# A change to a kernel

A Trainium2 kernel in Tile for eight cores. Each change is traced through the code before it is run; then its result is given, and at the end why.

## The inputs

From the reference program:

~~~python
D_MODEL = 2048
BATCH = 1
SEQ = 512
DEPTH = 1
CHUNK = 64
Q_BLOCK = 2 * CHUNK
MIX_WIDTH = D_MODEL
ATTN_WIDTH = MIX_WIDTH // 2
ATTN_HEADS = 8
ATTN_HEAD_DIM = ATTN_WIDTH // ATTN_HEADS
LRU_WIDTH = MIX_WIDTH - ATTN_WIDTH
LRU_BLOCKS = 8
LRU_BLOCK_DIM = LRU_WIDTH // LRU_BLOCKS
CONV_WIDTH = 4
LRU_C = 8.0
OFF_Q = 0
OFF_K = OFF_Q + ATTN_WIDTH
OFF_V = OFF_K + ATTN_WIDTH
OFF_F = OFF_V + ATTN_WIDTH
OFF_LX = OFF_F + ATTN_HEADS
OFF_LY = OFF_LX + LRU_WIDTH
IN_COLS = OFF_LY + LRU_WIDTH
PEER_HEADS = 8
PEER_N_KEYS = 128
PEER_N_EXPERTS = PEER_N_KEYS * PEER_N_KEYS
PEER_QUERY_DIM = 256
PEER_HALF = PEER_QUERY_DIM // 2
PEER_TOPK = 16
PEER_TOKEN_BLOCK = 128
N_ADA = 6
EPS = 1e-6
kernel_name = 'hymba_fox_rglru_peer_adaln'
_drawn_inputs = setup_float32
def setup_float32(seed: int = 0) -> dict:
    key = jax.random.key(0)
    ks = jax.random.split(key, 26)
    f32 = jnp.float32
    L, D = DEPTH, D_MODEL
    def nrm(k, shape, scale):
        return jax.random.normal(k, shape, f32) * scale
    a0 = jax.random.uniform(ks[12], (L, LRU_WIDTH), f32, 0.9, 0.999) ** (1.0 / LRU_C)
    return {
        'x': nrm(ks[0], (BATCH, SEQ, D), 1.0),
        'c': nrm(ks[1], (BATCH, D), 1.0),
        'w_ada': nrm(ks[2], (L, D, N_ADA * D), 0.5 * D ** -0.5),
        'b_ada': nrm(ks[3], (L, N_ADA * D), 0.01),
        'g_mix': 1.0 + nrm(ks[4], (L, D), 0.05),
        'w_in': nrm(ks[5], (L, D, IN_COLS), D ** -0.5),
        'b_f': jax.random.uniform(ks[6], (L, ATTN_HEADS), f32, 1.0, 4.0),
        'conv_w': nrm(ks[7], (L, CONV_WIDTH, LRU_WIDTH), CONV_WIDTH ** -0.5),
        'conv_b': nrm(ks[8], (L, LRU_WIDTH), 0.01),
        'lru_w_a': nrm(ks[9], (L, LRU_BLOCKS, LRU_BLOCK_DIM, LRU_BLOCK_DIM), LRU_BLOCK_DIM ** -0.5),
        'lru_b_a': nrm(ks[10], (L, LRU_WIDTH), 0.01),
        'lru_w_x': nrm(ks[11], (L, LRU_BLOCKS, LRU_BLOCK_DIM, LRU_BLOCK_DIM), LRU_BLOCK_DIM ** -0.5),
        'lru_b_x': nrm(ks[13], (L, LRU_WIDTH), 0.01),
        'lru_lambda': jnp.log(a0) - jnp.log1p(-a0),
        'g_attn_out': 1.0 + nrm(ks[14], (L, ATTN_WIDTH), 0.05),
        'g_lru_out': 1.0 + nrm(ks[15], (L, LRU_WIDTH), 0.05),
        'w_out': nrm(ks[16], (L, MIX_WIDTH, D), MIX_WIDTH ** -0.5),
        'g_ffn': 1.0 + nrm(ks[17], (L, D), 0.05),
        'peer_w_q': nrm(ks[18], (L, D, PEER_HEADS * PEER_QUERY_DIM), D ** -0.5),
        'peer_k1': nrm(ks[19], (L, PEER_HEADS, PEER_N_KEYS, PEER_HALF), PEER_HALF ** -0.5),
        'peer_k2': nrm(ks[20], (L, PEER_HEADS, PEER_N_KEYS, PEER_HALF), PEER_HALF ** -0.5),
        'peer_u': nrm(ks[21], (L, PEER_N_EXPERTS, D), D ** -0.5),
        'peer_v': nrm(ks[22], (L, PEER_N_EXPERTS, D), 1.0),
        'g_final': 1.0 + nrm(ks[23], (D,), 0.05),
    }
def setup_float32(seed=0):
    import zlib
    import numpy as np
    out = dict(_drawn_inputs(seed))
    spreads = {}
    factors = {'conv_b': 3.893,
     'lru_b_a': 39.652,
     'lru_b_x': 8.0,
     'g_attn_out': 2.847,
     'g_lru_out': 2.672}
    for name, (base, spread) in spreads.items():
        noise = np.random.default_rng([zlib.crc32(name.encode()), seed]).standard_normal(out[name].shape)
        drawn = base * np.exp(spread * noise) if base else spread * noise
        out[name] = __import__('jax').numpy.asarray(drawn.astype(out[name].dtype))
    for name, factor in factors.items():
        out[name] = (out[name] * factor).astype(out[name].dtype)
    return out
def setup_inputs():
    return {k: jnp.asarray(v).astype(jnp.bfloat16) for k, v in setup_float32(0).items()}
~~~

## The kernel

This version passes the check below.

~~~python
import numpy as np
import concourse.bass as bass
import concourse.tile as tile
from concourse import mybir
F32 = mybir.dt.float32
BF = mybir.dt.bfloat16
U32 = mybir.dt.uint32
ALU = mybir.AluOpType
ACT = mybir.ActivationFunctionType
AX = mybir.AxisListType
GROUPS = [list(range(8))]
A8 = ("core_a", "core_b", "hbm")
EPS = 1e-6
NEG = -1.0e30
def input_shard_spec():
    return {
        "conv_w": (None, None, A8),
        "conv_b": (None, A8),
        "lru_w_a": (None, A8, None, None),
        "lru_b_a": (None, A8),
        "lru_w_x": (None, A8, None, None),
        "lru_b_x": (None, A8),
        "lru_lambda": (None, A8),
        "g_attn_out": (None, A8),
        "g_lru_out": (None, A8),
        "w_out": (None, None, A8),
        "peer_w_q": (None, None, A8),
        "peer_k1": (None, A8, None, None),
        "peer_k2": (None, A8, None, None),
        "peer_u": (None, A8, None),
        "peer_v": (None, A8, None),
    }
def _consts():
    p = np.arange(128)
    ident = np.eye(128, dtype=np.float32)
    ones = np.ones((128, 128), np.float32)
    mask = np.where(p[None, :] <= p[:, None], 0.0, NEG).astype(np.float32)
    bs = (p[:, None] % 32 == p[None, :] % 32).astype(np.float32)
    return np.concatenate([ident, ones, mask, bs], 1)
def _consts_bf():
    import ml_dtypes
    p = np.arange(128)
    ident = np.eye(128)
    iota = np.tile(p[None, :], (128, 1)).astype(np.float64)
    m = np.arange(32)
    sela = (p[:, None] % 16 == m[None, :]).astype(np.float64)
    ones = np.ones((128, 32))
    tri = p[:, None] <= p[None, :]
    return np.concatenate([ident, iota, sela, ones, tri, np.ones((128, 128))], 1).astype(ml_dtypes.bfloat16)
def _band():
    import ml_dtypes
    x = np.arange(960)
    return (x[:, None] - 448 == np.arange(64)[None, :]).astype(ml_dtypes.bfloat16)
def kernel(tc, ins, outs):
    nc = tc.nc
    x, c, w_ada, b_ada = ins["x"], ins["c"], ins["w_ada"], ins["b_ada"]
    out = outs[0]
    V, S, G, P = nc.vector, nc.scalar, nc.gpsimd, nc.tensor
    pid = nc.partition_id()
    cf_d = nc.inline_tensor(_consts(), "cf")
    cb_d = nc.inline_tensor(_consts_bf(), "cb")
    band_d = nc.inline_tensor(_band(), "band")
    from contextlib import ExitStack
    with ExitStack() as es:
        cp = es.enter_context(tc.sbuf_pool(name="const", bufs=1))
        blk = es.enter_context(tc.sbuf_pool(name="blk", bufs=13))
        big = es.enter_context(tc.sbuf_pool(name="big", bufs=1))
        es2 = ExitStack()
        wk = es2.enter_context(tc.sbuf_pool(name="wk", bufs=2))
        tf = es2.enter_context(tc.sbuf_pool(name="tf", bufs=11))
        th = es2.enter_context(tc.sbuf_pool(name="th", bufs=11))
        ps = es.enter_context(tc.psum_pool(name="ps", bufs=8))
        def bank(shape=(128, 512), dt=F32):
            t = ps.tile(list(shape), dt, tag="b", name="pb")
            return t
        def blkt(shape, dt=BF):
            return blk.tile(shape, dt, tag="blk", name="blk")
        cf = cp.tile([128, 512], F32, name="cf")
        cb = cp.tile([128, 576], BF, name="cb")
        c_r = cp.tile([16, 128], BF, name="c_r")
        nc.sync.dma_start(out=c_r[:], in_=c[0, :].rearrange("(k p) -> k p", p=128))
        nc.sync.dma_start(out=cb[:], in_=cb_d[:, :])
        identf, onesf = cf[:, 0:128], cf[:, 128:256]
        maskf, bsf = cf[:, 256:384], cf[:, 384:512]
        identb, iotab, sela = cb[:, 0:128], cb[:, 128:256], cb[:, 256:288]
        onesb, trib, allb = cb[:, 288:320], cb[:, 320:448], cb[:, 448:576]
        vr = cp.tile([16, 128], BF, name="vr")
        for h in range(2):
            nc.scalar.dma_start(out=vr[6 * h:6 * h + 6, :],
                              in_=b_ada[0, :].rearrange("(j d) -> j d", j=6)[:, bass.ds(pid * 256 + 128 * h, 128)])
        for n, name in ((12, "g_mix"), (14, "g_ffn")):
            for h in range(2):
                nc.scalar.dma_start(out=vr[n + h:n + h + 1, :], in_=ins[name][0:1, bass.ds(pid * 256 + 128 * h, 128)])
        wada_v = w_ada[0, :, :].rearrange("(k p) (j d) -> p k j d", p=128, j=6)
        def load_ada(j):
            t0 = blkt([128, 8, 256])
            t1 = blkt([128, 8, 256])
            for h, t in ((0, t0), (1, t1)):
                nc.sync.dma_start(out=t[:], in_=wada_v[:, 8 * h:8 * h + 8, j, bass.ds(pid * 256, 256)])
            return t0, t1
        def load_x(i):
            t = blkt([128, 2048])
            nc.sync.dma_start(out=t[:], in_=x[0, 128 * i:128 * i + 128, :])
            xt.append(t)
        xt = []
        ada = {}
        ada[1] = load_ada(1)
        load_x(0)
        ada[0] = load_ada(0)
        brow = cp.tile([128, 256], BF, name="brow")
        nc.sync.dma_start(out=brow[:], in_=b_ada[0:1, bass.ds(pid * 256 + 5 * 2048, 256)].to_broadcast([128, 256]))
        for i in range(1, 4):
            load_x(i)
        nc.sync.dma_start(out=cf[:], in_=cf_d[:, :])
        win = big.tile([128, 16, 641], BF, name="win", tag="S1")
        w_in = ins["w_in"][0, :, :].rearrange("(k p) n -> p k n", p=128)
        def load_win(o, d, n):
            nc.sync.dma_start(out=win[:, :, d:d + n], in_=w_in[:, :, bass.ds(pid * n + o, n)])
        load_win(3080, 256, 128)
        def colload(name, src, n=1):
            t = cp.tile([128, n], BF, name=name + "_b")
            with nc.allow_non_contiguous_dma("small"):
                nc.sync.dma_start(out=t[:], in_=src)
            f = cp.tile([128, n], F32, name=name)
            G.tensor_copy(f[:], t[:])
            return f
        def vec(n):
            return ins[n][0, :].rearrange("(p o) -> p o", o=1)
        lam = colload("lam", vec("lru_lambda"))
        cw = colload("cw", ins["conv_w"][0, :, :].rearrange("i c -> c i"), 4)
        cbv = colload("cbv", vec("conv_b"))
        lba = colload("lba", vec("lru_b_a"))
        lbx = colload("lbx", vec("lru_b_x"))
        lwa = cp.tile([128, 128], BF, name="lwa")
        nc.sync.dma_start(out=lwa[:], in_=ins["lru_w_a"][0, 0, :, :])
        lwx = cp.tile([128, 128], BF, name="lwx")
        nc.sync.dma_start(out=lwx[:], in_=ins["lru_w_x"][0, 0, :, :])
        load_win(4104, 384, 128)
        load_win(2048, 512, 128)
        with nc.allow_non_contiguous_dma("f column"):
            load_win(3072, 640, 1)
        bf8 = cp.tile([1, 1], BF, name="bf8")
        nc.sync.dma_start(out=bf8[:], in_=ins["b_f"][0:1, bass.ds(pid, 1)])
        bf8f = cp.tile([1, 1], F32, name="bf8f")
        G.tensor_copy(bf8f[:], bf8[:])
        load_win(0, 0, 128)
        load_win(1024, 128, 128)
        gat = colload("gat", vec("g_attn_out"))
        glr = colload("glr", vec("g_lru_out"))
        R = big.tile([128, 6, 2048], BF, name="R")
        uT = {}
        PEU = (1, 2, 4, 5, 6, 7)
        def load_u(e):
            if e >= 16:
                return
            src = ins["peer_u"][0, 128 * e:128 * e + 128, :]
            if e in PEU:
                nc.sync.dma_start(out=R[:, e % 4, :], in_=src)
                return
            for a in range(4):
                nc.sync.dma_start(out=R[32 * a:32 * a + 32, e % 4, :].rearrange("p (g f) -> p g f", g=4),
                                  in_=src[:, 512 * a:512 * a + 512].rearrange("(g i) f -> i g f", g=4))
        def block(e):
            if e not in uT:
                uT[e] = blkt([128, 16, 128])
            return uT[e]
        def permute(e, q):
            S.copy(block(e)[:, 4 * q:4 * q + 4, :].rearrange("p m (r j) -> p m r j", r=8),
                   R[:, e % 4, :].rearrange("p (r m j) -> p m r j", r=8, m=16)[:, 4 * q:4 * q + 4])
            if q == 3:
                load_u(e + 4)
        def transpose_q(e, q):
            pb = bank([128, 512], BF)
            for k in range(4):
                P.transpose(pb[:, 128 * k:128 * k + 128], uT[e][:, 4 * q + k, :], identb)
            S.copy(uT[e][:, 4 * q:4 * q + 4, :].rearrange("p k e -> p (k e)"), pb[:])
        fills = [(e, g) for e in range(16) if e not in PEU for g in range(4)]
        def fill(n):
            for _ in range(n):
                e, g = fills.pop(0)
                V.transpose(block(e)[:, :, 32 * g:32 * g + 32],
                            R[:, e % 4, 512 * g:512 * g + 512].rearrange("p (r m j) -> p m r j", r=2, m=16))
                if g == 3:
                    load_u(e + 4)
        for j in (2, 4, 3, 5):
            ada[j] = load_ada(j)
        wo = [blkt([128, 8, 256]) for _ in range(2)]
        for h in range(2):
            nc.sync.dma_start(out=wo[h][:], in_=ins["w_out"][0, :, :].rearrange("(k p) n -> p k n", p=128)[:, 8 * h:8 * h + 8, :])
        for e in range(4):
            load_u(e)
        xs = big.tile([128, 4, 256], BF, name="xs")
        nc.sync.dma_start(out=xs[:], in_=x[0, :, :].rearrange("(i p) d -> p i d", p=128)[:, :, bass.ds(pid * 256, 256)])
        wq = [R[:, 4 + h, :].rearrange("p (k n) -> p k n", k=8) for h in range(2)]
        for h in range(2):
            for r in range(8):
                nc.sync.dma_start(out=wq[h][16 * r:16 * r + 16], in_=ins["peer_w_q"][0, :, :].rearrange("(r m j) n -> r j m n", r=8, m=16)[r, :, 8 * h:8 * h + 8, :])
        kks = cp.tile([128, 2, 128], BF, name="kks")
        nc.sync.dma_start(out=kks[:, 0, :], in_=ins["peer_k1"][0, 0, :, :])
        nc.sync.dma_start(out=kks[:, 1, :], in_=ins["peer_k2"][0, 0, :, :])
        selt = cp.tile([128, 4, 64], BF, name="selt")
        nc.sync.dma_start(out=selt[:], in_=band_d[bass.ds(448 - pid * 64, 512), :].rearrange("(i p) t -> p i t", p=128))
        gfr = cp.tile([128, 512], BF, name="gfr")
        for q in range(4):
            nc.sync.dma_start(out=gfr[32 * q:32 * q + 32, :], in_=ins["g_final"][512 * q:512 * q + 512].rearrange("(o f) -> o f", o=1).to_broadcast([32, 512]))
        ms = tc.manual_schedule(engines={mybir.EngineType.PE, mybir.EngineType.Activation, mybir.EngineType.DVE})
        ms.__enter__()
        eps_c = cp.tile([128, 1], F32, name="eps_c")
        V.memset(eps_c[:], EPS)
        def rsqrt_mean(dst, src, n):
            S.activation(dst, src, ACT.Ln, scale=1.0 / n, bias=eps_c[:])
            S.activation(dst, dst, ACT.Exp, scale=-0.5)
        def hilo(src, w, name, pool=None):
            t = (pool or wk).tile([128, 2, w], BF, name=name)
            V.tensor_copy(t[:, 0, :], src)
            V.tensor_sub(t[:, 1, :], src, t[:, 0, :])
            return t
        def spread(out, hl, i, rhs, start=True, stop=True):
            for b in range(2):
                P.matmul(out, lhsT=hl[:, b, i:i + 1].to_broadcast([128, 128]), rhs=rhs,
                         start=start and b == 0, stop=stop and b == 1)
        def allgather(dst, src, pat="R p f -> S p R f"):
            with tc.collective(replica_groups=GROUPS, shared_outs=[dst], sems=1) as cc:
                (rc,) = cc.sems
                inc = cc.remote_dma_broadcast_einops(dst, src, remote_sem=rc, repeat=pat)
                cc.wait_inc(rc, inc, acquire=[dst])
        def alltoall(dst, src, pat):
            with tc.collective(replica_groups=GROUPS, shared_outs=[dst], sems=1) as cc:
                (rc,) = cc.sems
                inc = cc.remote_dma_broadcast_einops(dst, src, remote_sem=rc, rearrange=pat)
                cc.wait_inc(rc, inc, acquire=[dst])
        pc0 = bank([128, 16], BF)
        P.transpose(pc0[:], c_r[:], identb[0:16, 0:16])
        pvr = bank([128, 16], BF)
        P.transpose(pvr[:], vr[:], identb[0:16, 0:16])
        bcol = cp.tile([128, 16], F32, name="bcol")
        scf = cp.tile([128, 16], F32, name="scf")
        sct = cp.tile([128, 16], F32, name="sct")
        scb = cp.tile([128, 16], BF, name="scb")
        V.tensor_copy(scf[:], pc0[:])
        S.activation(sct[:], scf[:], ACT.Tanh, scale=0.5)
        V.tensor_scalar(sct[:], sct[:], 1.0, 0.5, ALU.add, ALU.mult)
        V.tensor_mul(scb[:], sct[:], scf[:])
        S.preload_act_table_set("natural_log_exp_and_others")
        def mod_mm(j):
            pm = bank([128, 256])
            for k in range(16):
                P.matmul(pm[:], lhsT=scb[:, k:k + 1].to_broadcast([128, 128]), rhs=ada[j][k // 8][:, k % 8, :], start=(k == 0), stop=(k == 15))
            return pm
        def mod_col(j):
            pm = bank([128, 2])
            for h in range(2):
                for k in range(16):
                    P.matmul(pm[:, h:h + 1], lhsT=ada[j][k // 8][:, k % 8, 128 * h:128 * h + 128], rhs=scb[:, k:k + 1],
                             start=(k == 0), stop=(k == 15))
            return pm
        def mod_shift(dst, pm, j):
            V.tensor_tensor(dst, pm[:], bcol[:, j:12:6], ALU.add)
        def mod_scale(dst, pm, j, g):
            mod_shift(dst, pm, j)
            V.scalar_tensor_tensor(dst, dst, 1.0, bcol[:, g:g + 2], ALU.add, ALU.mult)
        m1 = cp.tile([128, 4], F32, name="m1")
        V.tensor_copy(bcol[:], pvr[:])
        mod_scale(m1[:, 0:2], mod_col(1), 1, 12)
        mod_shift(m1[:, 2:4], mod_col(0), 0)
        g1 = cp.tile([128, 8, 4], F32, name="g1")
        allgather(g1[:], m1[:])
        ssx = cp.tile([128, 4, 2], F32, name="ssx")
        rsx = cp.tile([128, 4], F32, name="rsx")
        htt = big.tile([128, 16, 512], BF, name="htt", tag="S2")
        ht = [htt[:, k, :] for k in range(16)]
        def x_stat(i, c):
            junk = big.tile([128, 2048], BF, name="junk", tag="S3")
            r = rsx[:, i:i + 1]
            S.activation(junk[:, 0:c], xt[i][:, 0:c], ACT.Square, accum_out=ssx[:, i, 0:1])
            if c < 2048:
                V.scalar_tensor_tensor(junk[:, c:], xt[i][:, c:], 1.0, xt[i][:, c:], ALU.mult, ALU.mult, accum_out=ssx[:, i, 1:2])
                V.tensor_scalar(ssx[:, i, 1:2], ssx[:, i, 1:2], 1.0 / 2048, EPS, ALU.mult, ALU.add)
            S.activation(r, ssx[:, i, 0:1], ACT.Ln, scale=1.0 / 2048, bias=ssx[:, i, 1:2] if c < 2048 else eps_c[:])
            S.activation(r, r, ACT.Exp, scale=-0.5)
        def x_scale(i):
            V.tensor_scalar(xt[i][:], xt[i][:], rsx[:, i:i + 1], None, ALU.mult)
        def x_tr(i, engines):
            for h in range(2):
                pb = bank([128, 8, 128], BF)
                for k in range(8):
                    P.transpose(pb[:, k, :], xt[i][:, 1024 * h + 128 * k:1024 * h + 128 * k + 128], identb)
                (V.tensor_copy if engines[h] == "V" else S.copy)(htt[:, 8 * h:8 * h + 8, 128 * i:128 * i + 128], pb[:])
        x_stat(0, 2048)
        x_stat(1, 2048)
        x_scale(0)
        x_stat(2, 1536)
        x_scale(1)
        x_tr(0, "VV")
        x_stat(3, 1408)
        x_scale(2)
        x_tr(1, "VA")
        x_scale(3)
        x_tr(2, "VA")
        x_tr(3, "VA")
        for k in range(16):
            ga, gb = g1[:, k // 2, k % 2:k % 2 + 1], g1[:, k // 2, 2 + k % 2:3 + k % 2]
            if k % 3 == 2:
                S.activation(ht[k], ht[k], ACT.Identity, scale=ga, bias=gb)
            else:
                V.tensor_scalar(ht[k], ht[k], ga, gb, ALU.mult, ALU.add)
        sp = cp.tile([128, 4], F32, name="sp")
        S.activation(sp[:, 0:1], lam[:], ACT.Abs)
        S.activation(sp[:, 0:1], sp[:, 0:1], ACT.Exp, scale=-1.0)
        S.activation(sp[:, 0:1], sp[:, 0:1], ACT.Ln, bias=1.0)
        V.tensor_scalar(sp[:, 1:2], lam[:], -1.0, 0.0, ALU.mult, ALU.max)
        V.tensor_add(sp[:, 0:1], sp[:, 0:1], sp[:, 1:2])
        V.tensor_scalar(sp[:, 2:3], sp[:, 0:1], 4.0, None, ALU.mult)
        V.tensor_scalar(sp[:, 3:4], sp[:, 0:1], -4.0, None, ALU.mult)
        hb = cp.tile([128, 2], F32, name="hb")
        V.tensor_scalar(hb[:, 0:1], lba[:], 0.5, None, ALU.mult)
        V.tensor_scalar(hb[:, 1:2], lbx[:], 0.5, None, ALU.mult)
        def proj(d):
            pb = bank()
            for k in range(16):
                P.matmul(pb[:], lhsT=win[:, k, d:d + 128], rhs=ht[k], start=(k == 0), stop=(k == 15))
            return pb
        def ftile(name):
            return tf.tile([128, 512], F32, name=name, tag="f")
        def htile(name):
            return th.tile([128, 512], BF, name=name, tag="h")
        msg = big.tile([128, 2, 520], BF, name="msg")
        lx = ftile("lx")
        S.copy(lx[:], proj(256)[:])
        xc = ftile("xc")
        V.tensor_scalar(xc[:], lx[:], cw[:, 3:4], cbv[:], ALU.mult, ALU.add)
        for s in range(1, 4):
            V.scalar_tensor_tensor(xc[:, s:512], lx[:, 0:512 - s], cw[:, 3 - s:4 - s], xc[:, s:512], ALU.mult, ALU.add)
        xcb = htile("xcb")
        S.copy(xcb[:], xc[:])
        gl = ftile("gl")
        S.activation(gl[:], proj(384)[:], ACT.Gelu_apprx_tanh)
        pr_ = bank()
        P.matmul(pr_[:], lhsT=lwa[:], rhs=xcb[:], start=True, stop=True)
        pi_ = bank()
        P.matmul(pi_[:], lhsT=lwx[:], rhs=xcb[:], start=True, stop=True)
        thr, thi, tz = ftile("thr"), ftile("thi"), ftile("tz")
        S.activation(thr[:], pr_[:], ACT.Tanh, scale=0.5, bias=hb[:, 0:1])
        S.activation(tz[:], thr[:], ACT.Tanh, scale=sp[:, 2:3], bias=sp[:, 2:3])
        S.activation(thi[:], pi_[:], ACT.Tanh, scale=0.5, bias=hb[:, 1:2])
        S.preload_act_table_set("natural_log_exp_and_others")
        aa = ftile("aa")
        S.activation(aa[:], thr[:], ACT.Exp, scale=sp[:, 3:4], bias=sp[:, 3:4])
        V.scalar_tensor_tensor(thi[:], thi[:], 1.0, xc[:], ALU.add, ALU.mult)
        V.tensor_mul(thr[:], aa[:], aa[:])
        V.scalar_tensor_tensor(tz[:], thr[:], 1.0, tz[:], ALU.add, ALU.mult)
        V.tensor_scalar(tz[:], tz[:], 1e-30, None, ALU.max)
        S.activation(tz[:], tz[:], ACT.Ln)
        S.activation(tz[:], tz[:], ACT.Exp, scale=0.5)
        bfb = bank([128, 1])
        P.matmul(bfb[:], lhsT=onesf[0:1, :], rhs=bf8f[:], start=True, stop=True)
        bfc = cp.tile([128, 1], F32, name="bfc")
        V.tensor_copy(bfc[:], bfb[:])
        vn = th.tile([128, 4, 128], BF, name="vn", tag="h")
        fc = wk.tile([128, 4], F32, name="fc", bufs=1)
        for i in range(4):
            pb = bank([128, 129])
            for k in range(16):
                P.matmul(pb[:], lhsT=htt[:, k, 128 * i:128 * i + 128], rhs=win[:, k, 512:641], start=(k == 0), stop=(k == 15))
            S.copy(vn[:, i, :], pb[:, 0:128])
            V.tensor_scalar(fc[:, i:i + 1], pb[:, 128:129], bfc[:], None, ALU.add)
        fa = wk.tile([128, 4], F32, name="fa", bufs=1)
        S.activation(fa[:], fc[:], ACT.Abs)
        S.activation(fa[:], fa[:], ACT.Exp, scale=-1.0)
        S.activation(fa[:], fa[:], ACT.Ln, bias=1.0)
        fm = wk.tile([128, 4], F32, name="fm", bufs=1)
        V.tensor_scalar(fm[:], fc[:], 0.0, None, ALU.min)
        nlf = wk.tile([128, 4], F32, name="nlf", bufs=1)
        V.tensor_sub(nlf[:], fa[:], fm[:])
        nls = wk.tile([128, 3], F32, name="nls", bufs=1)
        V.tensor_copy(nls[:, 0:1], nlf[:, 0:1])
        for i in range(2):
            V.tensor_add(nls[:, i + 1:i + 2], nls[:, i:i + 1], nlf[:, i + 1:i + 2])
        nlh = hilo(nlf[:], 4, "nlh")
        nsh = hilo(nls[:], 3, "nsh")
        V.scalar_tensor_tensor(tz[:], tz[:], 0.5, thi[:], ALU.mult, ALU.mult)
        hh = ftile("hh")
        V.tensor_tensor_scan(hh[:], aa[:], tz[:], 0.0, ALU.mult, ALU.add)
        V.tensor_mul(hh[:], hh[:], gl[:])
        sql = htile("sql")
        V.tensor_scalar(msg[:, :, 256:512], hh[:].rearrange("p (u t) -> p u t", u=2), glr[:], None, ALU.mult)
        qT, kT = htile("qT"), htile("kT")
        pq = proj(0)
        S.mul(qT[:], pq[:], 128 ** -0.5)
        S.activation(sql[:], hh[:], ACT.Square)
        pcum = bank()
        for i in range(4):
            spread(pcum[:, 128 * i:128 * i + 128], nlh, i, trib, stop=(i == 0))
            if i:
                spread(pcum[:, 128 * i:128 * i + 128], nsh, i - 1, allb, start=False)
        ncum, ncd = ftile("ncum"), ftile("ncd")
        S.copy(ncum[:], pcum[:])
        for i in range(4):
            V.tensor_add(ncd[:, 128 * i:128 * i + 128], pcum[:, 128 * i:128 * i + 128], maskf)
        pk = proj(128)
        S.copy(kT[:], pk[:])
        PT = [htile(f"PT{j}") for j in range(4)]
        pl = []
        for i in range(4):
            n = 128 * (i + 1)
            pb = bank()
            P.matmul(pb[:, 0:n], lhsT=qT[:, 128 * i:n], rhs=kT[:, 0:n], start=True, stop=True)
            pl.append(pb)
        prb = []
        def warm(n):
            pb = bank()
            for _ in range(n):
                P.matmul(pb[:], lhsT=identb, rhs=cb[:, 0:512], start=True, stop=True)
        def softmax_a(i):
            n = 128 * (i + 1)
            pb = pl[i]
            lg = ftile("lg")
            if i:
                V.tensor_add(lg[:, 0:n - 128], pb[:, 0:n - 128], ncum[:, 0:n - 128])
            V.tensor_add(lg[:, n - 128:n], pb[:, n - 128:n], ncd[:, n - 128:n])
            mx = wk.tile([128, 4], F32, name="mx", bufs=4)
            V.reduce_max(mx[:, 0:1], lg[:, 0:n], axis=AX.X)
            V.tensor_scalar(mx[:, 1:2], mx[:, 0:1], -1.0, None, ALU.mult)
            pr = ftile("pr")
            S.activation(pr[:, 0:n], lg[:, 0:n], ACT.Exp, bias=mx[:, 1:2], accum_out=mx[:, 2:3])
            return pr, mx
        def softmax_b(i, pr, mx):
            n = 128 * (i + 1)
            V.reciprocal(mx[:, 3:4], mx[:, 2:3])
            p = htile("prb")
            V.tensor_scalar(p[:, 0:n], pr[:, 0:n], mx[:, 3:4], None, ALU.mult)
            pt = bank([128, 512], BF)
            for j in range(i + 1):
                P.transpose(pt[:, 128 * j:128 * j + 128], p[:, 128 * j:128 * j + 128], identb)
            for j in range(i + 1):
                S.copy(PT[j][:, 128 * i:128 * i + 128], pt[:, 128 * j:128 * j + 128])
        mrg = big.tile([128, 2, 8, 520], BF, name="mrg", tag="S3")
        def merge_a(u):
            po = bank([128, 256])
            for i in (2 * u, 2 * u + 1):
                for j in range(i + 1):
                    P.matmul(po[:, 128 * (i % 2):128 * (i % 2) + 128], lhsT=vn[:, j, :], rhs=PT[j][:, 128 * i:128 * i + 128],
                             start=(j == 0), stop=(j == i))
            V.tensor_scalar(msg[:, u, 0:256], po[:], gat[:], None, ALU.mult)
            sqa = th.tile([128, 256], BF, name="sqa", tag="h")
            S.activation(sqa[:], po[:], ACT.Square)
            return sqa
        def merge_b(u, sqa):
            pst = bank([128, 4])
            for i in range(2):
                P.matmul(pst[:, 2 + i:3 + i], lhsT=sql[:, 256 * u + 128 * i:256 * u + 128 * i + 128], rhs=onesb[:, 0:1], start=True, stop=True)
            for i in range(2):
                P.matmul(pst[:, i:i + 1], lhsT=sqa[:, 128 * i:128 * i + 128], rhs=onesb[:, 0:1], start=True, stop=True)
            V.tensor_copy(msg[:, u, 512:516], pst[:])
            V.tensor_sub(msg[:, u, 516:520], pst[:], msg[:, u, 512:516])
            allgather(mrg[:, u], msg[:, u])
        msg2 = big.tile([128, 2, 2, 258], BF, name="msg2")
        m2 = cp.tile([128, 256], BF, name="m2")
        mid = big.tile([128, 10, 512], F32, name="mid", tag="S1")
        def wout_stats(u):
            st = wk.tile([128, 4], F32, name="st")
            V.tensor_reduce(st[:], mrg[:, u, :, 512:520].rearrange("p r (t s) -> p s r t", t=2), axis=AX.XY, op=ALU.add)
            rsm = wk.tile([128, 4], F32, name="rsm")
            rsqrt_mean(rsm[:], st[:], 1024)
            return rsm
        def wout_hilo(rsm, pool=None):
            return hilo(rsm[:], 4, "rsh", pool)
        def wout_half(pp, u, h, a):
            for r in range(8):
                P.matmul(pp[:, a, :], lhsT=wo[a][:, r, 128 * h:128 * h + 128], rhs=mrg[:, u, r, 256 * a:256 * a + 256],
                         start=(r == 0), stop=(r == 7))
        def wout_mm(u, h):
            pp = bank([128, 2, 256])
            for a in range(2):
                wout_half(pp, u, h, a)
            return pp
        def wout_scale(u, rsh):
            pb = bank([128, 4, 128])
            for i in range(4):
                spread(pb[:, i, :], rsh, i, identb)
            S.copy(mid[:, 2 + u, :], pb[:].rearrange("p a t -> p (a t)"))
        def wout_post(u, h, pp):
            rsb = halves(mid[:, 2 + u, :])
            x1T = halves(mid[:, u, :])
            t = halves(mid[:, 4 + h, :])
            V.scalar_tensor_tensor(t, pp[:], gcol[:, h:h + 1], rsb, ALU.mult, ALU.mult)
            V.tensor_add(t[:, 0, :], t[:, 0, :], xsT[:, h, 256 * u:256 * u + 256])
            V.tensor_add(x1T[:, h, :], t[:, 0, :], t[:, 1, :])
            S.activation(sqx[:, h, 256 * u:256 * u + 256], x1T[:, h, :], ACT.Square)
            V.tensor_scalar(msg2[:, u, h, 0:256], x1T[:, h, :], gcol[:, 2 + h:3 + h], None, ALU.mult)
        def wout_sums(u):
            ps2 = bank([128, 2])
            for i in range(2):
                for h in range(2):
                    P.matmul(ps2[:, i:i + 1], lhsT=sqx[:, h, 256 * u + 128 * i:256 * u + 128 * i + 128], rhs=onesb[:, 0:1],
                             start=(h == 0), stop=(h == 1))
            V.tensor_copy(mst[:, u, 0:2], ps2[:])
            V.tensor_sub(mst[:, u, 2:4], ps2[:], mst[:, u, 0:2])
        def wout_tail(u, post):
            n = 257 if u == 0 else 256
            with tc.collective(replica_groups=GROUPS, shared_outs=[zst[:, u], zr[:, u]], sems=2) as cc:
                ra, rb = cc.sems
                inc = 0
                for h in range(2):
                    if h:
                        post()
                    for a in range(8):
                        inc += cc.remote_dma_broadcast_einops(zr[:, u, 8 * h + a, 0:n], msg2[16 * a:16 * a + 16, u, h, 0:n],
                                                              remote_sem=rb, repeat="R p f -> S (R p) f")
                wout_sums(u)
                ia = cc.remote_dma_broadcast_einops(zst[:, u], mst[:, u], remote_sem=ra, repeat="R p f -> S p R f")
                cc.wait_inc(ra, ia, acquire=[zst[:, u]])
                cc.wait_inc(rb, inc, acquire=[zr[:, u]])
        gcol = cp.tile([128, 6], F32, name="gcol")
        s0 = softmax_a(0)
        s1 = softmax_a(1)
        pm2 = mod_col(2)
        pm4 = mod_col(4)
        softmax_b(0, *s0)
        softmax_b(1, *s1)
        s2 = softmax_a(2)
        sq0 = merge_a(0)
        s3 = softmax_a(3)
        softmax_b(2, *s2)
        merge_b(0, sq0)
        softmax_b(3, *s3)
        mod_shift(gcol[:, 0:2], pm2, 2)
        mod_scale(gcol[:, 2:4], pm4, 4, 14)
        pm3 = mod_col(3)
        sq1 = merge_a(1)
        mod_shift(gcol[:, 4:6], pm3, 3)
        xsT = big.tile([128, 2, 512], BF, name="xsT")
        pxs = []
        for h in range(2):
            pb = bank([128, 512], BF)
            for i in range(4):
                P.transpose(pb[:, 128 * i:128 * i + 128], xs[:, i, 128 * h:128 * h + 128], identb)
            pxs.append(pb)
        merge_b(1, sq1)
        rs0 = wout_stats(0)
        rsh0 = wout_hilo(rs0, cp)
        for h in range(2):
            S.copy(xsT[:, h, :], pxs[h][:])
        warm(3)
        ppa = bank([128, 2, 256])
        wout_half(ppa, 0, 0, 0)
        wout_scale(0, rsh0)
        wout_half(ppa, 0, 0, 1)
        ppb = wout_mm(0, 1)
        permute(1, 0)
        permute(1, 1)
        transpose_q(1, 0)
        transpose_q(1, 1)
        es2.close()
        wk = es.enter_context(tc.sbuf_pool(name="wk2", bufs=2, reuse_waits="tile"))
        mst = wk.tile([128, 2, 4], BF, name="mst", bufs=1)
        zst = wk.tile([128, 2, 8, 4], BF, name="zst", bufs=1)
        x1n = big.tile([128, 4, 256], BF, name="x1n")
        sqx = wk.tile([128, 2, 512], BF, name="sqx", bufs=1)
        zr = big.tile([128, 2, 16, 258], BF, name="zr", tag="S2")
        ga2b = big.tile([128, 2048], BF, name="ga2b")
        def halves(ap):
            return ap.rearrange("p (a t) -> p a t", a=2)
        V.tensor_copy(msg2[:, 0, :, 256:257], gcol[:, 4:6].unsqueeze(2))
        wout_post(0, 0, ppa)
        pm5 = mod_mm(5)
        wout_tail(0, lambda: wout_post(0, 1, ppb))
        rs1 = wout_stats(1)
        rsh1 = wout_hilo(rs1)
        kkT = cp.tile([128, 2, 128], BF, name="kkT")
        pkk = bank([128, 2, 128], BF)
        for h in range(2):
            P.transpose(pkk[:, h, :], kks[:, h, :], identb)
        S.copy(kkT[:], pkk[:])
        gbias = cp.tile([128, 16], F32, name="gbias")
        qbias = cp.tile([128, 2], F32, name="qbias")
        rs2b = wk.tile([128, 2, 256], BF, name="rs2b", bufs=1)
        def x1_rows(u):
            for i in range(2):
                pb = bank([128, 256])
                for h in range(2):
                    P.transpose(pb[:, 128 * h:128 * h + 128], mid[:, u, 256 * h + 128 * i:256 * h + 128 * i + 128], identf)
                S.copy(x1n[:, 2 * u + i, :], pb[:])
        def h2v(k, u):
            return zr[:, u, k, 0:257 if u == 0 else 256]
        qq = wk.tile([128, 2, 512], BF, name="qq", bufs=1)
        scs = []
        def h2_stats(u):
            st2 = wk.tile([128, 2], F32, name="st2")
            V.tensor_reduce(st2[:], zst[:, u].rearrange("p r (t s) -> p s r t", t=2), axis=AX.XY, op=ALU.add)
            rs2 = wk.tile([128, 2], F32, name="rs2")
            rsqrt_mean(rs2[:], st2[:], 2048)
            return rs2
        def h2_hilo(rs2):
            return hilo(rs2[:], 2, "rs2h")
        def h2_scale(u, rs2h):
            prs = bank([128, 256])
            for i in range(2):
                spread(prs[:, 128 * i:128 * i + 128], rs2h, i, identb)
            S.copy(rs2b[:, u, :], prs[:])
        def h2_apply(u):
            for g in range(4):
                zg = zr[:, u, 4 * g:4 * g + 4, 0:256]
                V.tensor_tensor(zg, zg, rs2b[:, u, :].unsqueeze(1).to_broadcast([128, 4, 256]), ALU.mult)
        def queries_mm(u, pq, ks):
            for k in ks:
                for h in range(2):
                    P.matmul(pq[h][:], lhsT=wq[k // 8][:, k % 8, 128 * h:128 * h + 128], rhs=h2v(k, u), start=(k == 0), stop=(k == 15))
        def queries_new(u):
            return [bank([128, 257 - u]) for _ in range(2)]
        def queries_out(u, pq):
            for h in range(2):
                if u == 0:
                    V.tensor_copy(qbias[:, h:h + 1], pq[h][:, 256:257])
                V.tensor_scalar(qq[:, h, 256 * u:256 * u + 256], pq[h][:, 0:256], qbias[:, h:h + 1], None, ALU.add)
        def keys(u):
            for i in (2 * u, 2 * u + 1):
                pb = bank([128, 2, 128])
                for h in range(2):
                    P.matmul(pb[:, h, :], lhsT=qq[:, h, 128 * i:128 * i + 128], rhs=kkT[:, h, :], start=True, stop=True)
                sc = wk.tile([128, 2, 128], F32, name="sc", bufs=4)
                S.copy(sc[:], pb[:])
                scs.append(sc)
        gta = big.tile([128, 16, 512], BF, name="gta", tag="S3")
        def score_mm(e, u):
            pb = bank([128, 257 - u])
            for k in range(16):
                P.matmul(pb[:], lhsT=uT[e][:, k, :], rhs=h2v(k, u), start=(k == 0), stop=(k == 15))
            return pb
        def score_act(e, u, pb):
            if u == 0:
                S.copy(gbias[:, e:e + 1], pb[:, 256:257])
            S.activation(gta[:, e, 256 * u:256 * u + 256], pb[:, 0:256], ACT.Gelu_apprx_tanh, bias=gbias[:, e:e + 1])
        def score(e, u):
            score_act(e, u, score_mm(e, u))
        iotai = iotab[:, 0:16]
        v16 = wk.tile([128, 4, 2, 16], F32, name="v16", bufs=1)
        i16 = wk.tile([128, 4, 2, 16], U32, name="i16", bufs=1)
        vs = wk.tile([128, 4, 16], F32, name="vs", bufs=1)
        ic = wk.tile([128, 4, 16], U32, name="ic", bufs=1)
        info = wk.tile([128, 3, 64], BF, name="info", bufs=1)
        nms = wk.tile([128, 4, 4], F32, name="nms", bufs=1)
        ohs = {}
        def topk_a(i):
            sc = scs[i]
            tm = wk.tile([128, 2, 128], F32, name="tm", bufs=1)
            for f in (lambda h: V.max(v16[:, i, h, 0:8], sc[:, h, :]),
                      lambda h: V.max_index(i16[:, i, h, 0:8], v16[:, i, h, 0:8], sc[:, h, :]),
                      lambda h: V.match_replace(tm[:, h, :], v16[:, i, h, 0:8], sc[:, h, :], -3.0e38),
                      lambda h: V.max(v16[:, i, h, 8:16], tm[:, h, :]),
                      lambda h: V.max_index(i16[:, i, h, 8:16], v16[:, i, h, 8:16], tm[:, h, :])):
                for h in range(2):
                    f(h)
            cd = wk.tile([128, 16, 16], F32, name="cd", bufs=1)
            V.tensor_tensor(cd[:], v16[:, i, 0, :].unsqueeze(2).to_broadcast([128, 16, 16]),
                            v16[:, i, 1, :].unsqueeze(1).to_broadcast([128, 16, 16]), ALU.add)
            cdf = cd[:].rearrange("p a b -> p (a b)")
            tc2 = wk.tile([128, 256], F32, name="tc2", bufs=1)
            V.max(vs[:, i, 0:8], cdf)
            V.max_index(ic[:, i, 0:8], vs[:, i, 0:8], cdf)
            V.match_replace(tc2[:], vs[:, i, 0:8], cdf, -3.0e38)
            V.max(vs[:, i, 8:16], tc2[:])
            V.max_index(ic[:, i, 8:16], vs[:, i, 8:16], tc2[:])
            V.tensor_scalar(nms[:, i, 0:1], vs[:, i, 0:1], -1.0, None, ALU.mult)
            ifl = wk.tile([128, 2, 16], BF, name="ifl")
            V.tensor_copy(ifl[:], i16[:, i])
            au = wk.tile([128, 2, 16], U32, name="au")
            V.tensor_scalar(au[:, 0, :], ic[:, i, :], 4, None, ALU.logical_shift_right)
            V.tensor_scalar(au[:, 1, :], ic[:, i, :], 15, None, ALU.bitwise_and)
            af = wk.tile([128, 2, 16], BF, name="af")
            V.tensor_copy(af[:], au[:])
            oh = wk.tile([128, 2, 16, 16], BF, name="oh")
            for h in range(2):
                for k8 in range(2):
                    V.tensor_tensor(oh[:, h, :, 8 * k8:8 * k8 + 8], iotae[:, 0:16, :],
                                    af[:, h, 8 * k8:8 * k8 + 8].unsqueeze(1).to_broadcast([128, 16, 8]), ALU.is_equal)
            ohs[i] = oh
            (G if i in (1, 2) else V).tensor_tensor(oh[:], oh[:], ifl[:].unsqueeze(3).to_broadcast([128, 2, 16, 16]), ALU.mult)
        def topk_b(i):
            sf = wk.tile([128, 2, 16], F32, name="sf")
            V.tensor_reduce(sf[:], ohs[i][:].rearrange("p h a k -> p h k a"), axis=AX.X, op=ALU.add)
            V.tensor_copy(info[:, 0:2, 16 * i:16 * i + 16], sf[:])
        def topk_softmax():
            ew = wk.tile([128, 4, 16], F32, name="ew", bufs=1)
            for i in range(4):
                S.activation(ew[:, i, :], vs[:, i, :], ACT.Exp, bias=nms[:, i, 0:1], accum_out=nms[:, i, 1:2])
            V.reciprocal(nms[:, :, 2:3], nms[:, :, 1:2])
            V.tensor_tensor(info[:, 2, :].rearrange("p (i k) -> p i k", i=4), ew[:], nms[:, :, 2:3].to_broadcast([128, 4, 16]), ALU.mult)
        v15 = wk.tile([128, 2048], BF, name="v15", bufs=1)
        iotae = wk.tile([128, 128, 8], BF, name="iotae", bufs=1)
        x1r = wk.tile([128, 4, 256], BF, name="x1r", bufs=1)
        ppa = bank([128, 2, 256])
        wout_half(ppa, 1, 0, 0)
        wout_scale(1, rsh1)
        wout_half(ppa, 1, 0, 1)
        ppb2 = wout_mm(1, 1)
        permute(1, 2)
        wout_post(1, 0, ppa)
        transpose_q(1, 2)
        r0 = h2_stats(0)
        r0 = h2_hilo(r0)
        h2_scale(0, r0)
        permute(1, 3)
        transpose_q(1, 3)
        wout_tail(1, lambda: wout_post(1, 1, ppb2))
        x1_rows(0)
        h2_apply(0)
        permute(2, 0)
        pq0 = queries_new(0)
        queries_mm(0, pq0, range(14))
        queries_mm(0, pq0, range(14, 16))
        permute(2, 1)
        transpose_q(2, 0)
        transpose_q(2, 1)
        permute(2, 2)
        fill(4)
        V.tensor_tensor(m2[:], pm5[:], brow[:], ALU.add)
        queries_out(0, pq0)
        pb0 = score_mm(0, 0)
        V.tensor_copy(iotae[:], iotab.unsqueeze(2).to_broadcast([128, 128, 8]))
        r1 = h2_stats(1)
        r1 = h2_hilo(r1)
        keys(0)
        h2_scale(1, r1)
        permute(2, 3)
        pb1 = score_mm(1, 0)
        transpose_q(2, 2)
        transpose_q(2, 3)
        h2_apply(1)
        score_act(0, 0, pb0)
        score_act(1, 0, pb1)
        V.memset(v15[:, 0:1], 0.0)
        topk_a(0)
        score(2, 0)
        pq1 = queries_new(1)
        queries_mm(1, pq1, range(16))
        queries_out(1, pq1)
        fill(4)
        score(0, 1)
        x1_rows(1)
        with tc.collective(replica_groups=GROUPS, shared_outs=[x1r[:], ga2b[:]], sems=2) as cc:
            ra, rg = cc.sems
            ia = cc.remote_dma_broadcast_einops(x1r[:].rearrange("p i f -> p (i f)"), x1n[:].rearrange("p i f -> p (i f)"),
                                                remote_sem=ra, rearrange="R (S p) f -> S (R p) f")
            ig = cc.remote_dma_broadcast_einops(ga2b[:].rearrange("p (r f) -> p r f", r=8), m2[:], remote_sem=rg, repeat="R p f -> S p R f")
            cc.wait_inc(ra, ia, acquire=[x1r[:]])
            cc.wait_inc(rg, ig, acquire=[ga2b[:]])
        W1 = big.tile([128, 10240], BF, name="W1", tag="S1")
        x1f = W1[:, 8192:10240].rearrange("p (i f) -> p i f", i=4)
        G.memset(x1f, 0.0)
        for r in range(8):
            nc.sync.dma_start(out=x1f[32 * (r // 2):32 * (r // 2) + 16, :, 256 * (r % 2):256 * (r % 2) + 256], in_=x1r[16 * r:16 * r + 16, :, :])
        inr = big.tile([128, 8, 192], BF, name="inr")
        def send_info():
            allgather(inr[:], info[:].rearrange("p a b -> p (a b)"))
        tT = []
        wsend = W1[:, 0:8192].rearrange("p (i t) -> p i t", t=64)
        inq = big.tile([128, 12, 8, 16], BF, name="inq")
        def own_tokens():
            V.tensor_copy(inq[:], inr[:].rearrange("p r (a k) -> p a r k", k=16))
            fill(2)
            for a in range(3):
                pb = bank([128, 64])
                for i in range(4):
                    P.matmul(pb[:], lhsT=inq[:, 4 * a + i, :, :].rearrange("p r k -> p (r k)"), rhs=selt[:, i, :],
                             start=(i == 0), stop=(i == 3))
                t = wk.tile([128, 64], BF, name=f"tT{a}", bufs=1)
                V.tensor_copy(t[:], pb[:])
                tT.append(t)
        def weights(t8):
            o2 = wk.tile([128, 128, 8], BF, name="o2", bufs=2)
            o1 = wk.tile([128, 128, 8], BF, name="o1", bufs=2)
            tb = [tT[a][:, 8 * t8:8 * t8 + 8].unsqueeze(1).to_broadcast([128, 128, 8]) for a in range(3)]
            V.tensor_tensor(o1[:], iotae[:], tb[0], ALU.is_equal)
            V.tensor_tensor(o2[:], iotae[:], tb[1], ALU.is_equal)
            V.tensor_tensor(o2[:], o2[:], tb[2], ALU.mult)
            for g in range(2):
                pb = bank([128, 4, 128])
                for u in range(4):
                    P.matmul(pb[:, u, :], lhsT=o2[:, :, 4 * g + u], rhs=o1[:, :, 4 * g + u], start=True, stop=True)
                t4 = 2 * t8 + g
                S.copy(wsend[:, :, 4 * t4:4 * t4 + 4], pb[:].rearrange("p t i -> p i t"))
        if True:
            for e in range(1, 16):
                if e == 1:
                    topk_a(1)
                    topk_b(0)
                if e == 2:
                    keys(1)
                    topk_a(2)
                    topk_b(1)
                    topk_a(3)
                    topk_b(2)
                    topk_b(3)
                if 1 <= e < 5:
                    for q in range(4):
                        permute(e + 3, q)
                if 2 <= e < 6:
                    for q in range(4):
                        transpose_q(e + 2, q)
                if e == 5:
                    fill(4)
                if e == 6:
                    topk_softmax()
                    send_info()
                    fill(6)
                if e == 8:
                    own_tokens()
                if e == 9:
                    fill(4)
                if e == 12:
                    fill(4)
                if e > 2:
                    score(e, 0)
                    if 9 <= e < 13:
                        weights(2 * e - 18)
                score(e, 1)
                if 9 <= e < 13:
                    weights(2 * e - 17)
                if e in (10, 11):
                    fill(4)
                if e == 12:
                    fill(len(fills))
        assert not fills
        wrc = R[:, 0:4, :].rearrange("p a (b i t) -> p (a b) i t", b=2, i=16)
        alltoall(R[:, 0:4, :].rearrange("p a (b f) -> p (a b) f", b=2), wsend.rearrange("p (s i) t -> p s (i t)", s=8),
                 "R p S f -> S p R f")
        for e0, e1 in ((0, 12), (12, 16)):
            for r in range(8):
                gs = gta[:, e0:e1, 64 * r:64 * r + 64]
                V.tensor_tensor(gs, gs, wrc[:, r, e0:e1, :], ALU.mult)
        vt = []
        for e in range(16):
            if e < 13:
                t = blkt([128, 2048])[:]
            elif e < 15:
                t = R[:, e - 9, :]
            else:
                t = v15[:]
            nc.sync.dma_start(out=t, in_=ins["peer_v"][0, 128 * e:128 * e + 128, :])
            vt.append(t)
        pcr = W1[:, 0:8192].rearrange("p (u f) -> p u f", u=4)
        def expert_out(i, w, hook=None):
            py = [bank() for _ in range(2)]
            last = i == 3 and w == 1
            c0 = 1024 * w
            def evac(q):
                c = c0 + 512 * q
                V.tensor_mul(pcr[:, i % 2, c:c + 512], py[q][:], ga2b[:, c:c + 512])
            def mm(e, q):
                P.matmul(py[q][:], lhsT=gta[:, e, 128 * i:128 * i + 128], rhs=vt[e][:, c0 + 512 * q:c0 + 512 * q + 512],
                         start=(e == 0), stop=(e == 15))
            def send(a, b):
                alltoall(pcr[:, 2 + i % 2, a:b], pcr[:, i % 2, a:b], "R (S p) f -> S (R p) f")
            if last:
                for q in range(2):
                    for e in range(16):
                        mm(e, q)
                        if q == 0 and e == 7:
                            hook()
                    evac(q)
                    send(c0 + 512 * q, c0 + 512 * q + 512)
            else:
                for e in range(16):
                    for q in range(2):
                        mm(e, q)
                    if e == 7 and hook:
                        hook()
                for q in range(2):
                    evac(q)
                send(c0, c0 + 1024)
        fst = {}
        def finish_a(i):
            ry = pcr[:, 2 + i % 2, :]
            pf = bank()
            for q in range(4):
                P.matmul(pf[32 * q:32 * q + 32, :], lhsT=sela, rhs=ry[:, 512 * q:512 * q + 512], start=True, stop=True,
                         tile_position=(0, 32 * q))
            xx = wk.tile([128, 512], F32, name="xx", bufs=1)
            jk = wk.tile([128, 512], BF, name="jk", bufs=1)
            if i == 0:
                S.preload_act_table_set("natural_log_exp_and_others")
            fs = wk.tile([128, 4], F32, name="fs")
            for h in range(2):
                c = slice(256 * h, 256 * h + 256)
                V.tensor_add(xx[:, c], pf[:, c], x1f[:, i, c])
                S.activation(jk[:, c], xx[:, c], ACT.Square, accum_out=fs[:, h:h + 1])
            V.tensor_mul(xx[:], xx[:], gfr[:])
            fst[i] = (xx, fs)
        def finish_b(i):
            xx, fs = fst[i]
            pz = bank([128, 1])
            for h in range(2):
                P.matmul(pz[:], lhsT=bsf, rhs=fs[:, h:h + 1], start=(h == 0), stop=(h == 1))
            rsqrt_mean(fs[:, 2:3], pz[:], 2048)
            fo = wk.tile([128, 512], BF, name="fo", bufs=1)
            V.tensor_scalar(fo[:, 0:320], xx[:, 0:320], fs[:, 2:3], None, ALU.mult)
            S.mul(fo[:, 320:512], xx[:, 320:512], fs[:, 2:3])
            fr = big.tile([128, 8, 512], BF, name="fr", tag="S2")
            with tc.collective(replica_groups=GROUPS, shared_outs=[fr[:]], sems=2) as cc:
                inc = [0, 0]
                for q in range(4):
                    inc[q // 2] += cc.remote_dma_broadcast_einops(fr[32 * q:32 * q + 16], fo[32 * q:32 * q + 16, :],
                                                                  remote_sem=cc.sems[q // 2], repeat="R p f -> S p R f")
                for h in range(2):
                    cc.wait_inc(cc.sems[h], inc[h], acquire=[fr[64 * h:64 * h + 64]])
            ov = out[0, 128 * i:128 * i + 128, :].rearrange("(r p) (q f) -> q p r f", p=16, q=4)
            for q in range(4):
                nc.sync.dma_start(out=ov[q], in_=fr[32 * q:32 * q + 16, :, :])
        if True:
            for i in range(4):
                expert_out(i, 0)
                if i:
                    finish_a(i - 1)
                expert_out(i, 1, (lambda: finish_b(i - 1)) if i else None)
            finish_a(3)
            finish_b(3)
        ms.__exit__(None, None, None)
~~~

## The check

Each version is built for the chip and then run in the instruction-level simulator with its race detector on. The run must end, and the outputs must be finite and agree with the reference within bounds. A version can fail by a data race, a semaphore race, a deadlock, NaN or inf, wrong values, a read of memory that it has not written, or a refusal by the build. The simulator fills memory that was never written with NaN and refuses most reads of bytes that still belong to an earlier tile. Tile gives a tile its slot at its first write; tiles of one tag take their slots in the order in which the code first writes them, while other ready work may be reordered; a deadlock over slots is found when the kernel is built.

## Change 1, to the kernel above

~~~diff
--- before.py
+++ after.py
@@ -539,6 +539,7 @@
         merge_b(1, sq1)
         rs0 = wout_stats(0)
         rsh0 = wout_hilo(rs0, cp)
+        fill(2)
         for h in range(2):
             S.copy(xsT[:, h, :], pxs[h][:])
         warm(3)
@@ -567,6 +568,7 @@
         wout_tail(0, lambda: wout_post(0, 1, ppb))
         rs1 = wout_stats(1)
         rsh1 = wout_hilo(rs1)
+        fill(2)
         kkT = cp.tile([128, 2, 128], BF, name="kkT")
         pkk = bank([128, 2, 128], BF)
         for h in range(2):
@@ -695,6 +697,7 @@
         wout_half(ppa, 1, 0, 1)
         ppb2 = wout_mm(1, 1)
         permute(1, 2)
+        V.tensor_copy(iotae[:], iotab.unsqueeze(2).to_broadcast([128, 128, 8]))
         wout_post(1, 0, ppa)
         transpose_q(1, 2)
         r0 = h2_stats(0)
@@ -702,40 +705,39 @@
         h2_scale(0, r0)
         permute(1, 3)
         transpose_q(1, 3)
-        wout_tail(1, lambda: wout_post(1, 1, ppb2))
         x1_rows(0)
         h2_apply(0)
+        pq0 = queries_new(0)
+        queries_mm(0, pq0, range(16))
+        wout_tail(1, lambda: wout_post(1, 1, ppb2))
+        queries_out(0, pq0)
         permute(2, 0)
-        pq0 = queries_new(0)
-        queries_mm(0, pq0, range(14))
-        queries_mm(0, pq0, range(14, 16))
         permute(2, 1)
+        pb0 = score_mm(0, 0)
+        keys(0)
         transpose_q(2, 0)
         transpose_q(2, 1)
         permute(2, 2)
-        fill(4)
-        V.tensor_tensor(m2[:], pm5[:], brow[:], ALU.add)
-        queries_out(0, pq0)
-        pb0 = score_mm(0, 0)
-        V.tensor_copy(iotae[:], iotab.unsqueeze(2).to_broadcast([128, 128, 8]))
-        r1 = h2_stats(1)
-        r1 = h2_hilo(r1)
-        keys(0)
-        h2_scale(1, r1)
         permute(2, 3)
+        V.memset(v15[:, 0:1], 0.0)
+        topk_a(0)
         pb1 = score_mm(1, 0)
         transpose_q(2, 2)
         transpose_q(2, 3)
-        h2_apply(1)
+        r1 = h2_stats(1)
+        r1 = h2_hilo(r1)
+        h2_scale(1, r1)
         score_act(0, 0, pb0)
         score_act(1, 0, pb1)
-        V.memset(v15[:, 0:1], 0.0)
-        topk_a(0)
+        h2_apply(1)
         score(2, 0)
+        topk_a(1)
         pq1 = queries_new(1)
         queries_mm(1, pq1, range(16))
         queries_out(1, pq1)
+        V.tensor_tensor(m2[:], pm5[:], brow[:], ALU.add)
         fill(4)
+        topk_b(0)
         score(0, 1)
         x1_rows(1)
         with tc.collective(replica_groups=GROUPS, shared_outs=[x1r[:], ga2b[:]], sems=2) as cc:
@@ -783,12 +785,10 @@
         if True:
             for e in range(1, 16):
                 if e == 1:
-                    topk_a(1)
-                    topk_b(0)
+                    keys(1)
+                    topk_b(1)
                 if e == 2:
-                    keys(1)
                     topk_a(2)
-                    topk_b(1)
                     topk_a(3)
                     topk_b(2)
                     topk_b(3)
~~~

### Trace

1. Hunks in order.
 - After `rsh0`: `fill(2)` (V.transpose from R[:,0] into a blk-tag tile).
 - After `rsh1`: `fill(2)`.
 - `iotae` copy moved up before `wout_post(1, 0, ppa)`.
 - Large hunk: `x1_rows(0)`, `h2_apply(0)`, `queries_mm(0)` precede `wout_tail(1)`; `keys(0)`, `topk_a(0)`, `topk_a(1)`, `topk_b(0)`, the `m2` add and `h2_*(1)` are reordered; one `fill(4)` goes.
 - Loop: e==1 runs `keys(1)`, `topk_b(1)`; e==2 runs topk_a(2), topk_a(3), topk_b(2), topk_b(3).

2. Fill count. The list is e = 0,3,8..15 times 4 = 40. Before the loop, the old code took 4+4; the new code takes 2+2+4 = 8. The loop takes 4+6+2+4+4+4+4 and then the rest, so `assert not fills` still holds. The new first pair is (0,0),(0,1); the second (0,2),(0,3), which calls `load_u(4)` into R[:,0]. Both V reads of R[:,0] precede that DMA in the code. `score_mm(0, 0)` comes after all four quarters, so uT[0] is whole.

3. Does block(0) find a blk slot at the first fill? Tiles before it: ada1 2, x0 1, ada0 2, x1-3 3, ada2 2, ada4 2, ada3 2, ada5 2, wo 2 = 18 on 13 slots. By this point mod_col(1), (0), (2), (4), (3) and the x transposes are issued ahead. Only ada5 and wo (4 tiles) are held, leaving 9. Block order becomes 0,1,2,3 in place of 1,2,0,3; all four are live by the loop either way. Block 4 comes at e==1, after mod_mm(5) and the wo matmuls. No cycle results.

4. `iotae` early: its tile is made beside `v15`, before the new line. It lies in `wk2`, whose bytes belonged to pools closed by `es2.close()`; `reuse_waits="tile"` and the readers of the old tiles all lie earlier in code. `rsh0`, read around that boundary, is in `cp`. Its first reader, topk_a(0), is later.

5. Can `queries_mm(0)` before `wout_tail(1)` hang across cores? PE waits for collective 0 before `wout_sums(1)`, now through `queries_mm(0)` too. Collective 0 needs only each core's wout_tail(0), all issued earlier. V already waited there, through h2_stats(0), in front of wout_tail(1). The new V order is h2_apply(0), then `wout_post(1, 1, ppb2)`, then the ps2 copies, then queries_out(0). ppb2 was computed earlier on PE; ps2 needs sqx from ACT, whose Square follows V's x1T. No edge points backwards. Memory: x1_rows(0) reads mid[:,0]; post writes mid[:,1] and mid[:,5]. Remote writes for u=1 land in zr[:,1], while queries read zr[:,0].

6. PSUM slots, eight. pm5 stays until the moved `m2` add. During queries: pm5, ppb2, pq0 x2 = 4, then ps2 = 5, with the x1_rows banks draining by ACT copies queued earlier. After queries_out(0): pm5, pb0, then keys and transpose banks freed by ACT in the same order as PE fills them, then pb1, prs. pb0 and pb1 wait for score_act, which follows the prs copy; held are pm5, pb0, pb1, leaving five to rotate. pq1 x2 plus pm5 is three before `m2` frees pm5. Tile waits on each release, so no bank has two owners.

7. Top-k data. keys(0) appends scs[0] and scs[1], so topk_a(1) before keys(1) has its input. keys(1) at e==1 reads qq[:, :, 256:512], written by queries_out(1) earlier, and appends scs[2], scs[3] before topk_a(2). `sc` has four buffers. kkT is copied before all of this.

8. `oh` has two slots: ohs[0], ohs[1]. topk_a(2) needs ohs[0]'s, released by topk_b(0) before score(0,1). topk_a(3) now precedes topk_b(2), but needs ohs[1]'s, released by topk_b(1) at e==1. Had that release come after topk_a(3), V would lock; it does not. The multiply for i=1 and 2 on G touches SBUF only. ifl for i=3 waits for G's i=1 read; that G work depends on earlier V writes.

9. Remaining reads: h2_apply(1) precedes queries_mm(1) and score(0,1); qbias is written in queries_out(0) before u=1 uses it; gbias for 0,1,2 is written by u=0 score_act first. m2 is written before its collective. info is filled for 0..3 before send_info at e==6. R: load_u(5), (6), (7) follow the last reads of e=1,2,3.

10. Same-engine neighbours: the Trainium skill's Vector engine page warns that a read after write needs a wait; these new neighbours are ordinary tile accesses, for which Tile generates every semaphore. The riskiest new access is topk_a(3)'s write into ohs[1]'s slot, closed by `topk_b(1)` at e==1. The forecast is a pass.

Verdict before the run: it passes the check (chance of passing: 88 in 100).

### Result

The version passed the check.

## Why change 1 passed

A near version read memory that it had not written, or went out of bounds:

~~~text
concourse.bass_interp.WorkerFailure: Worker process crashed during simulation: 1 (exit code 1), 2 (exit code 1), 3 (exit code 1), 4 (exit code 1), 5 (exit code 1), 6 (exit code 1), 7 (exit code 1), 8 (exit code 1)
Worker 1 raised RuntimeError: Attempt to read data for sbuf tensor iotae_1125 (id: 148) accessed memory that's uninitialized
(The other workers' errors are in this exception's `raised`, and on stderr.)
~~~

From that version to this one:

~~~diff
--- before.py
+++ after.py
@@ -698,4 +698,5 @@
         ppb2 = wout_mm(1, 1)
         permute(1, 2)
+        V.tensor_copy(iotae[:], iotab.unsqueeze(2).to_broadcast([128, 128, 8]))
         wout_post(1, 0, ppa)
         transpose_q(1, 2)
@@ -736,5 +737,4 @@
         queries_out(1, pq1)
         V.tensor_tensor(m2[:], pm5[:], brow[:], ALU.add)
-        V.tensor_copy(iotae[:], iotab.unsqueeze(2).to_broadcast([128, 128, 8]))
         fill(4)
         topk_b(0)
~~~

The weakest place is `topk_a(0)` and `topk_a(1)`, which this change moves ahead of `V.tensor_tensor(m2[:], pm5[:], brow[:], ALU.add)`. Each builds its one-hots from `iotae[:, 0:16, :]` with `ALU.is_equal`, so `iotae` must be filled before the first of them.

In this version `V.tensor_copy(iotae[:], iotab.unsqueeze(2).to_broadcast([128, 128, 8]))` stands after `permute(1, 2)`, ahead of both calls. It writes all 128 x 128 x 8 elements, and its source `iotab` lies in the loaded constant `cb`.

The near version differs only in that line: there it stood after the `m2` add, behind both top-k calls. The dependency tracker orders a read behind writes that the code has already made; a write later in the text cannot feed it. The simulator stopped on `iotae_1125` with "accessed memory that's uninitialized". The message names the tensor, not the reader; the first reader in code order is `topk_a(0)`. The rule comes from the check's text and the message.

The other moved reads also have earlier writers: `keys(0)` appends `scs[0]` and `scs[1]` before the two calls, and `topk_b(1)` reads `ohs[1]` before `topk_a(3)` takes that slot of the two-buffer `oh`.

On a chip. No chip run of this version is shown, and a pass in the simulator leaves that open.

The trace in hindsight. The forecast was right. Step 4 decided it, in "Its first reader, topk_a(0), is later", though step 10 ranked the `oh` slot as the riskiest access instead.

Step 2's count holds: the 8 fills before the loop, the loop's 28 and the last 4 make 40.

Step 3 counts 18 tiles correctly, but "Only ada5 and wo (4 tiles) are held, leaving 9" rests on release order that was argued, not run. The build settles that doubt, as it does step 6's bank rotation. Step 5's doubt about a cross-core hang is settled too; a `wait_inc` holds users of its acquired buffers, which agrees with that step.

Step 8 is loose in "topk_a(3) now precedes topk_b(2)": the kernel before the change already had that order, and of the calls around it `topk_b(1)` is the one that moved, from between `topk_a(2)` and `topk_a(3)` to e==1.

To carry over. When a change moves consumers such as top-k earlier, find the write of every constant tile they read, here `iotae`, and check that it still stands before the first consumer in code order.
